# A change to a kernel

A Trainium2 kernel in raw Bass. Each change is traced through the code before it is run; then its result is given, and at the end why.

## The inputs

From the reference program:

~~~python
D_MODEL = 1024
BATCH = 1
SEQ = 1024
DEPTH = 1
DEC_BATCH = 8
DEC_SEQ = 8
PAST_LEN = 4096
PAGE_SIZE = 128
N_HEADS = 8
HEAD_DIM = 64
N_KV_HEADS = 2
GROUP = N_HEADS // N_KV_HEADS
ATTN_DIM = N_HEADS * HEAD_DIM
KV_DIM = N_KV_HEADS * HEAD_DIM
N_IDX_HEADS = 4
IDX_DIM = 64
TOPK_MAX = 256
CONV_DIM = D_MODEL - ATTN_DIM
CONV_WIDTH = 3
MIX_DIM = ATTN_DIM + CONV_DIM
D_FF = 2816
PLE_DIM = 256
ROPE_THETA = 10000.0
RMS_EPS = 1e-6
Q_BLOCK = 128
_SPLITS = (ATTN_DIM, KV_DIM, KV_DIM, N_IDX_HEADS * IDX_DIM, IDX_DIM, N_IDX_HEADS, CONV_DIM, CONV_DIM, CONV_DIM)
PROJ_DIM = ATTN_DIM + 2 * KV_DIM + N_IDX_HEADS * IDX_DIM + IDX_DIM + N_IDX_HEADS + 3 * CONV_DIM
kernel_name = 'hybrid_dsa_shortconv_macaron_step'
_drawn_inputs = setup_inputs
def setup_inputs(seed: int = 0) -> dict:
    key = jax.random.key(seed)
    ks = jax.random.split(key, 32)
    f32 = jnp.float32
    n_pages = PAST_LEN // PAGE_SIZE
    n_pool = (DEC_BATCH * n_pages * 5) // 4
    def nrm(k, shape, scale):
        return jax.random.normal(k, shape, f32) * scale
    def gain(k, shape):
        return 1.0 + 0.05 * jax.random.normal(k, shape, f32)
    page_table = jax.random.permutation(ks[0], n_pool)[:DEC_BATCH * n_pages].reshape(DEC_BATCH, n_pages).astype(jnp.int32)
    return {
        'x_prompt': nrm(ks[1], (BATCH, SEQ, D_MODEL), 1.0),
        'x_sample': nrm(ks[2], (DEC_BATCH, DEC_SEQ, D_MODEL), 1.0),
        'cache_k': nrm(ks[3], (DEPTH, n_pool, PAGE_SIZE, N_KV_HEADS, HEAD_DIM), 1.0),
        'cache_v': nrm(ks[4], (DEPTH, n_pool, PAGE_SIZE, N_KV_HEADS, HEAD_DIM), 1.0),
        'cache_idx_k': nrm(ks[5], (DEPTH, n_pool, PAGE_SIZE, IDX_DIM), 1.0),
        'state_conv': nrm(ks[6], (DEPTH, DEC_BATCH, CONV_WIDTH - 1, CONV_DIM), 1.0),
        'page_table': page_table,
        'p_prompt': nrm(ks[7], (DEPTH, BATCH, SEQ, PLE_DIM), 1.0),
        'p_sample': nrm(ks[8], (DEPTH, DEC_BATCH, DEC_SEQ, PLE_DIM), 1.0),
        'g_ffn1': gain(ks[9], (DEPTH, D_MODEL)),
        'w1_gate': nrm(ks[10], (DEPTH, D_MODEL, D_FF), D_MODEL ** -0.5),
        'w1_up': nrm(ks[11], (DEPTH, D_MODEL, D_FF), D_MODEL ** -0.5),
        'w1_down': nrm(ks[12], (DEPTH, D_FF, D_MODEL), D_FF ** -0.5),
        'g_mix': gain(ks[13], (DEPTH, D_MODEL)),
        'w_in': nrm(ks[14], (DEPTH, D_MODEL, PROJ_DIM), D_MODEL ** -0.5),
        'conv_w': nrm(ks[15], (DEPTH, CONV_WIDTH, CONV_DIM), CONV_WIDTH ** -0.5),
        'w_out': nrm(ks[16], (DEPTH, MIX_DIM, D_MODEL), MIX_DIM ** -0.5),
        'g_ffn2': gain(ks[17], (DEPTH, D_MODEL)),
        'w2_gate': nrm(ks[18], (DEPTH, D_MODEL, D_FF), D_MODEL ** -0.5),
        'w2_up': nrm(ks[19], (DEPTH, D_MODEL, D_FF), D_MODEL ** -0.5),
        'w2_down': nrm(ks[20], (DEPTH, D_FF, D_MODEL), D_FF ** -0.5),
        'g_ple': gain(ks[21], (DEPTH, D_MODEL)),
        'w_ple_gate': nrm(ks[22], (DEPTH, D_MODEL, D_MODEL), D_MODEL ** -0.5),
        'w_ple_proj': nrm(ks[23], (DEPTH, PLE_DIM, D_MODEL), PLE_DIM ** -0.5),
        'g_final': gain(ks[24], (D_MODEL,)),
    }
def setup_inputs(seed=0):
    import zlib
    import numpy as np
    out = dict(_drawn_inputs(seed))
    spreads = {}
    factors = {'g_ffn2': 3.735, 'g_ple': 7.362}
    for name, (base, spread) in spreads.items():
        noise = np.random.default_rng([zlib.crc32(name.encode()), seed]).standard_normal(out[name].shape)
        drawn = base * np.exp(spread * noise) if base else spread * noise
        out[name] = __import__('jax').numpy.asarray(drawn.astype(out[name].dtype))
    for name, factor in factors.items():
        out[name] = (out[name] * factor).astype(out[name].dtype)
    return out
~~~

## The kernel

This version passes the check below. Parts that the changes do not touch are left out, as marked.

~~~python
import numpy as np
import concourse.bass as bass
from concourse import mybir
from contextlib import ExitStack
f32, f32r, bf16, i32 = mybir.dt.float32, mybir.dt.float32r, mybir.dt.bfloat16, mybir.dt.int32
ALU, ACT, AX = mybir.AluOpType, mybir.ActivationFunctionType, mybir.AxisListType
D, FF = 1024, 2816
SEQ, NB, DT = 1024, 8, 8
T = SEQ + NB * DT
KT, FT = D // 128, FF // 128
PAIRS = FT // 2
PAST, PAGE = 4096, 128
PAGES = PAST // PAGE
NPOOL = NB * PAGES * 5 // 4
TOPK = 256
HALF = PAST // 2
HW = HALF + DT
NS = PAST + DT
CH = [(0, 364), (364, 362), (726, 362)]
N_IN, N_OUT, N_PLE = 21, 8, 8
T_K, T_Q, T_V, T_CONV = 3, 4, 8, 9
NEG = -3.0e38
STRUCK = -3.3e38
OFF = -float(2 ** 100)
W_READY = 16 + 1
DVE_LO = {4: 1, 7: 4}
POOL_LO = [kt for kt in range(KT) if kt not in DVE_LO.values()]
def ffn_tail():
    for c in range(3):
        for m in range(KT):
            yield "down", c, m
            if c and m == 1:
                yield "sums", c - 1, 0
            if c and m == 2:
                yield "spread", c - 1, 0
            if c and 3 <= m < 7:
                yield "scale", c - 1, 2 * (m - 3)
                yield "scale", c - 1, 2 * (m - 3) + 1
    yield "sums", 2, 0
    yield "spread", 2, 0
    for kt in range(KT):
        yield "scale", 2, kt
def tile_tail():
    for c in range(3):
        yield "head", c, 0
        if c:
            yield "sums", c - 1, 0
        yield "rest", c, 0
        if c:
            yield "spread", c - 1, 0
            for kt in range(KT):
                yield "scale", c - 1, kt
    yield "sums", 2, 0
    yield "spread", 2, 0
    for kt in range(KT):
        yield "scale", 2, kt
def first_norm():
    for c in range(3):
        for m in range(KT):
            yield "down", c, m
        yield "sums", c, 0
        yield "spread", c, 0
        for kt in range(KT):
            yield "scale", c, kt
def program(nc, x_in, consts_in, ident_in, sel_in, wg_in, ptab_in, rope_in, w_gu, w_d, w_ring, w_pp,
            idx_pages, kv_pages, p_in, y_out, k_out, v_out, ik_out, conv_out, x_spill, idx_flat):
    ctx = ExitStack()
    with ctx:
        def at(name, shape, dt, offset):
            return nc.alloc_sbuf_tensor_at(name, shape, dt, offset=16512 + offset)
        def sem(name):
            return ctx.enter_context(nc.semaphore(name))
# ... lines 73 to 82 left out
        ptab = at("ptab", [1, NB * PAGES], i32, 3584)
# ... lines 84 to 95 left out
        xn_hi = at("xn_hi", [128, KT, T], f32r, 40960)
        xn_lo = at("xn_lo", [128, KT, T], f32r, 75776)
        h_hi = at("h_hi", [128, 2, T], f32r, 135168)
        h_lo = at("h_lo", [128, 2, T], f32r, 143872)
        gu_hi = [at(f"gu_hi{s}", [128, 2, KT, 128], f32r, o) for s, o in enumerate((168960, 110592))]
        gu_lo = [at(f"gu_lo{s}", [128, 2, KT, 128], f32r, o) for s, o in enumerate((177152, 118784))]
# ... lines 102 to 123 left out
        V = at("V", [128, 8, 128], f32, 178688)
# ... lines 125 to 141 left out
        WT = at("WT", [128, 2, 128], f32, 211328)
        kn = at("kn", [128, NB * DT], f32, 212352)
        idxp = [at(f"idxp{s}", [128, 4, 512], f32, 40960 + 8192 * s) for s in range(2)]
        R = [at(f"R{s}", [128, 2, 512], f32, 57344 + 4096 * s) for s in range(2)]
# ... lines 146 to 162 left out
        PT = [at("PT0", [128, 8, 128], f32, 45056), at("PT1", [128, 8, 128], f32, 49152)]
# ... lines 164 to 171 left out
        kv = [at(f"kv{s}", [128, PAGES, 256], f32, 110592 + 32768 * s) for s in range(3)]
# ... lines 173 to 179 left out
        ps = ctx.enter_context(nc.psum_tensor("ps", [128, 8, 512], f32))
# ... lines 181 to 183 left out
        def block_cols(b):
            o = 128 * (b * (b + 1) // 2)
            return scores[:, o:o + 128 * (b + 1)]
        def halves(u):
            return 1 if u // 8 < 4 else 2
        def logits(u):
            k = halves(u)
            return ps[:, 2 * (u % 2):2 * (u % 2) + k, 0:128 * (u // 8 + 1) // k]
# ... lines 192 to 196 left out
        F = []
# ... lines 198 to 218 left out
        kv_loaded = [sem(f"kv_loaded{s}") for s in range(3)]
# ... lines 220 to 228 left out
        def wait(eng, s, v):
            if v > 0:
                eng.wait_ge(s, v)
        def x_final(eng, k, c, m):
            if k == 0:
                eng.wait_ge(x_loaded[c], 16)
            elif k in (1, 3):
                eng.wait_ge(F[k // 2]["acc_done"], 2 + 24 * (PAIRS - 1) + 8 * c + m + 1)
            elif k == 2:
                eng.wait_ge(wo_added, 3 * m + c + 1)
            else:
                eng.wait_ge(ple_done, 3 * m + c + 1)
        def steps_to(k, c, m, tiles):
            return 3 * tiles * k + (3 * m + c + 1 if k in (2, 4) else tiles * c + m + 1)
        def add_square(eng, k, c, m):
            if m == 0:
                return
            o, n = CH[c]
            done = steps_to(k, c, m - 1, KT - 1)
            eng.wait_ge(sq_done, steps_to(k, c, m, KT))
            wait(eng, ssq_done, done - 1)
            eng.tensor_tensor(ssq[:, o:o + n], (sq[k][0] if m == 1 else ssq)[:, o:o + n], sq[k][m][:, o:o + n], ALU.add).then_inc(ssq_done, 1)
        def normed(eng, k, c):
            eng.wait_ge(xn_pool, len(POOL_LO) * (3 * k + c + 1))
            eng.wait_ge(xn_dve, len(DVE_LO) * (3 * k + c + 1))
        block = ctx.enter_context(nc.Block())
        @block.sync
        def _(sp):
            sp.dma_start(x[:, :, 0:CH[0][1]], x_in[:, :, 0:CH[0][1]]).then_inc(x_loaded[0], 16)
            for dst, src in ((consts[:, :], consts_in), (ident[:, :, :], ident_in), (ptab[:, :], ptab_in),
                             (conv_st[:, :, :, :], p_in[1]), (wgt[:, :, :], wg_in)):
                sp.dma_start(dst, src).then_inc(consts_loaded, 16)
            sp.dma_start(hf[:, 0:2, 0:256], sel_in).then_inc(sel_loaded, 16)
            def page_numbers(first):
                return nc.values_load_multi_w_load_instructions(ptab[0:1, bass.ds(first, 8)], engines=(mybir.EngineType.SP,),
                                                                min_val=0, max_val=NPOOL - 1)[1]
            def gather(i, j):
                for r, page in enumerate(page_numbers(i * PAGES + j)):
                    sp.dma_start(idx_flat[bass.ds(i, 1), :, bass.ds(j * PAGE + r * PAGE, PAGE)],
                                 idx_pages[bass.ds(page, 1)]).then_inc(idx_gathered, 16)
            def ffn_loads(f, i, beside):
                with sp.Fori(0, 2) as s:
                    sp.wait_ge(F[f]["gu_ready"], i * 2 + s + 1)
                    sp.dma_start(raw_gu[:, :, :, :], w_gu[f][bass.ds(i * 2 + s, 1)].rearrange("o p a k n -> p (o a) k n")).then_inc(F[f]["gu_loaded"], 16)
                    if beside:
                        gather(i, s * 8)
                with sp.Fori(0, 2) as s:
                    sp.wait_ge(F[f]["d_ready"], i * 2 + s + 1)
                    sp.dma_start(raw_d[:, :], w_d[f][bass.ds(i * 2 + s, 1)].rearrange("o p n -> p (o n)")).then_inc(F[f]["d_loaded"], 16)
                    if beside:
                        gather(i, s * 8 + 16)
# ... lines 280 to 284 left out
            def ring_load(w):
                wait(sp, wi_ready, w - 1)
                sp.dma_start(wraw[w % 2][:, :, :], w_ring[w]).then_inc(wi_loaded[w % 2], 16)
            sp.wait_ge(F[0]["gu_ready"], 1 + 2 * PAIRS)
            ring_load(0)
            ring_load(1)
            for c, (o, n) in enumerate(CH):
                x_final(sp, 1, c, KT - 1)
                sp.dma_start(x_spill[:, :, o:o + n], x[:, :, o:o + n]).then_inc(x_spilled, 16)
            sp.wait_ge(F[0]["down_done"], W_READY + 24 * PAIRS)
            sp.dma_start(rope[:, :, :], rope_in).then_inc(rope_loaded, 16)
            for w in range(2, N_IN):
# ... lines 297 to 300 left out
            sp.dma_start(ik_out, ikT[0:64, :]).then_inc(stored, 16)
            sp.wait_ge(z_free, 3 * T_V + 3)
            sp.dma_start(v_out, vT[:, :]).then_inc(stored, 16)
            sp.wait_ge(z_done, 3 * N_IN)
            sp.wait_ge(idx_gathered, 16 * NB * PAGES)
            def idx_load(kc):
                wait(sp, si_mm, 2 * (kc - 1))
                sp.dma_start(idxp[kc % 2][:, :, :],
                             idx_flat[:, :, kc * 512:kc * 512 + 512].rearrange("(pr b) d k -> (b d) pr k", b=2)).then_inc(idx_loaded[kc % 2], 16)
            for kc in range(8):
                idx_load(kc)
            def kv_load(b):
                with sp.Fori(0, PAGES // 8) as j:
                    for r, page in enumerate(page_numbers(j * 8 + b * PAGES)):
                        sp.dma_start(kv[b % 3][:, bass.ds(j * 8 + r, 1), :], kv_pages[bass.ds(page, 1)].rearrange("o p n -> p o n")).then_inc(kv_loaded[b % 3], 16)
            sp.wait_ge(rope_pool, 5)
            kv_load(0)
            sp.wait_ge(conv_done, 4)
            sp.dma_start(conv_out, conv_new[:, :, :]).then_inc(stored, 16)
            sp.wait_ge(stored, 64)
            sp.wait_ge(o_done, 32)
            sp.wait_ge(qbd_ready, 1)
            for b in range(1, NB):
                if b >= 3:
                    sp.wait_ge(s_pv, b - 2)
                kv_load(b)
            sp.wait_ge(s_pv, NB - 1)
# ... lines 328 to 337 left out
            with sp.Fori(0, PAIRS) as i:
                ffn_loads(1, i, False)
            sp.wait_ge(F[1]["gu_ready"], 1 + 2 * PAIRS)
            ring_load(N_IN + N_OUT)
            ring_load(N_IN + N_OUT + 1)
            sp.wait_ge(F[1]["down_done"], W_READY + 24 * PAIRS)
            sp.dma_start(pe_raw[:, :, :], p_in[0]).then_inc(pe_loaded, 16)
            normed(sp, 3, 2)
# ... lines 346 to 356 left out
        def _(pool):
            nc.gpsimd.memset(ones[:, :], 1.0)
            nc.gpsimd.memset(zero[:, :], 0.0)
            nc.gpsimd.memset(eps[:, :], 1e-6).then_inc(memset_done, 1)
            def norm(k, order):
                for what, c, m in order:
                    o, n = CH[c]
                    if what == "down" and k and m in (2, 4, 6):
                        add_square(nc.gpsimd, k, c, m)
                    elif what == "scale" and m in POOL_LO and k < 4:
                        pool.wait_ge(xn_hi_done, KT * (3 * k + c) + m + 1)
                        nc.gpsimd.tensor_tensor(xn_lo[:, m, o:o + n], sq[k][m][:, o:o + n], xn_hi[:, m, o:o + n].bitcast(f32), ALU.subtract).then_inc(xn_pool, 1)
            def ffn(f):
                s_ = F[f]
                pool.drain().then_inc(s_["gu_ready"], 1)
                pool.drain().then_inc(s_["d_ready"], 1)
                def split_gu(i, s):
                    pool.wait_ge(s_["gu_loaded"], i * 32 + 16 * (s + 1))
                    pool.wait_ge(s_["up_done"], i * 6 + (3 * s + 1))
                    nc.gpsimd.tensor_tensor(gu_hi[s][:, :, :, :], raw_gu[:, :, :, :], zero[:, :].unsqueeze(2).unsqueeze(3).to_broadcast([128, 2, KT, 128]), ALU.add).then_inc(s_["gu_hi_done"], 1)
                    pool.wait_ge(s_["gu_hi_done"], i * 2 + (s + 1))
                    nc.gpsimd.tensor_tensor(gu_lo[s][:, :, :, :], raw_gu[:, :, :, :], gu_hi[s][:, :, :, :].bitcast(f32), ALU.subtract).then_inc(s_["gu_ready"], 1)
                def split_d(i):
                    pool.wait_ge(s_["down_done"], i * 24 + W_READY)
                    for s in range(2):
                        pool.wait_ge(s_["d_loaded"], i * 32 + 16 * (s + 1))
                        nc.gpsimd.tensor_tensor(d_hi[:, s, :], raw_d[:, :], zero[:, :].to_broadcast([128, D]), ALU.add).then_inc(s_["d_hi_done"], 1)
                        pool.wait_ge(s_["d_hi_done"], i * 2 + (s + 1))
                        nc.gpsimd.tensor_tensor(d_lo[:, s, :], raw_d[:, :], d_hi[:, s, :].bitcast(f32), ALU.subtract).then_inc(s_["d_ready"], 1)
                split_gu(0, 0)
                norm(2 * f, tile_tail() if f else first_norm())
                if f == 1:
                    pool.wait_ge(z_done, 3 * (N_IN + N_OUT))
                split_gu(0, 1)
                pool.wait_ge(xn_dve, len(DVE_LO) * (6 * f + 3))
                split_d(0)
                with pool.Fori(1, PAIRS) as i:
                    split_gu(i, 0)
                    split_gu(i, 1)
                    split_d(i)
            def ring_lo(w):
                pool.wait_ge(wi_hi_done, w + 1)
                nc.gpsimd.tensor_tensor(wi_lo[w % 2][:, :, :], wraw[w % 2][:, :, :], wi_hi[w % 2][:, :, :].bitcast(f32), ALU.subtract).then_inc(wi_ready, 1)
# ... lines 400 to 405 left out
            def step(ins, s, count):
                count[0] += 1
                ins.then_inc(s, 1)
                pool.wait_ge(s, count[0])
            rsteps, csteps = [0], [0]
            g = nc.gpsimd
            for t in range(T_K, N_IN):
# ... lines 413 to 426 left out
                if t >= T_CONV and (t - T_CONV) % 3 == 1:
# ... lines 428 to 438 left out
                    for lag in (1, 2):
# ... lines 440 to 442 left out
                        st(g.tensor_tensor(us(yb)[:, :, 0:lag], us(yb)[:, :, 0:lag], cstmp[:, lag - 1, :, 2 - lag:2], ALU.add))
                    pool.drain().then_inc(conv_summed, 1)
                if t >= T_CONV and (t - T_CONV) % 3 == 2:
                    pool.wait_ge(z_free, 3 * t + 3)
# ... lines 447 to 458 left out
            def split(hi, lo, raw, zeros, done):
                g.tensor_tensor(hi, raw, zeros, ALU.add).then_inc(att_hi_done, 1)
                att_parts[0] += 1
                pool.wait_ge(att_hi_done, att_parts[0])
                return g.tensor_tensor(lo, raw, hi.bitcast(f32), ALU.subtract).then_inc(done, 1)
# ... lines 464 to 499 left out
        def _(act):
            A = nc.scalar.activation
# ... lines 502 to 504 left out
            def square(k, c, m):
                o, n = CH[c]
                x_final(act, k, c, m)
                A(sq[k][m][:, o:o + n], x[:, m, o:o + n], ACT.Square).then_inc(sq_done, 1)
            def norm(k, order, step_square):
                for what, c, m in order:
                    o, n = CH[c]
                    if what == step_square:
                        square(k, c, KT - 1 if k in (2, 4) else m)
                    elif what == "sums":
                        act.wait_ge(sums_done, 3 * k + c + 1)
                        A(rstd[:, c % 2, 0, :], ps[:, c, 0:3], ACT.Sqrt, bias=eps[:, :], scale=1.0 / D).then_inc(rms_done, 1)
                    elif what == "scale" and k < 4:
                        act.wait_ge(xnf_done, KT * (3 * k + c) + m + 1)
                        A(xn_hi[:, m, o:o + n], sq[k][m][:, o:o + n], ACT.Copy).then_inc(xn_hi_done, 1)
            def ffn(f):
                s_ = F[f]
                normed(act, 2 * f, 2)
                with act.Fori(0, PAIRS) as i:
                    for s in range(2):
                        for c, (o, n) in enumerate(CH):
                            u = i * 6 + (3 * s + c)
                            act.wait_ge(s_["gate_done"], u + 1)
                            act.wait_ge(s_["hmul_done"], u + 1)
                            A(silu[:, c, 0:n], ps[:, c, 0:n], ACT.Silu).then_inc(s_["silu_done"], 1)
                            act.wait_ge(s_["hmul_done"], u + 4)
                            act.wait_ge(s_["down_done"], i * 24 + (8 * c + 1))
                            A(h_hi[:, s, o:o + n], hf[:, c, 0:n], ACT.Copy).then_inc(s_["h_hi_done"], 1)
            def ring_hi(w):
                act.wait_ge(wi_loaded[w % 2], 16 * (w // 2 + 1))
                if w in (0, N_IN + N_OUT):
                    act.wait_ge(F[w // N_IN]["up_done"], 4 + 6 * PAIRS)
                elif w < N_IN + N_OUT:
                    wait(act, z_done, 3 * (w - 1))
                else:
                    wait(act, pg_done, 3 * (w - 1 - N_IN - N_OUT))
                A(wi_hi[w % 2][:, :, :], wraw[w % 2][:, :, :], ACT.Copy).then_inc(wi_hi_done, 1)
# ... lines 542 to 619 left out
            G = 0
            def pt_evac(u, G):
                nblk = u // 8 + 1
                for o in range(0, nblk, 4):
                    k = min(4, nblk - o)
                    act.wait_ge(tr_done, G + 1)
                    if o == 0:
                        wait(act, pv_done, u - 1)
                    A(PT[u % 2][:, o:o + k, :].rearrange("p a b -> p (a b)"), ps[:, 4 + G % 2, 0:128 * k], ACT.Copy).then_inc(pt_done, 1)
                    G += 1
                return G
            for u in range(65):
# ... lines 632 to 636 left out
                if u >= 1:
                    G = pt_evac(u - 1, G)
# ... lines 639 to 654 left out
            for c, (o, n) in enumerate(CH):
                A(xn_hi[:, 4:8, o:o + n], convf[:, :, o:o + n], ACT.Copy).then_inc(mix_hi, 1)
                if c == 0:
                    act.wait_ge(o_done, 32)
                if c == 2:
                    act.wait_ge(s_o, NB)
                A(xn_hi[:, 0:4, o:o + n], attn[:, :, o:o + n], ACT.Copy).then_inc(mix_hi, 1)
                if c == 0:
                    ring_hi(N_IN + 1)
# ... lines 664 to 674 left out
            def ple_hi(m):
                if m:
                    ring_hi(N_IN + N_OUT + m)
                act.wait_ge(pp_loaded[m % 2], 16 * (m // 2 + 1))
                wait(act, pj_done, 3 * (m - 1))
                A(pp_hi[m % 2][:, :, :], pp_raw[m % 2][:, :, :], ACT.Copy).then_inc(pp_hi_done, 1)
# ... lines 681 to 683 left out
            def sigmoid(m, c):
                o, n = CH[c]
                act.wait_ge(pg_done, 3 * m + c + 1)
                wait(act, pmul_done, 3 * (m - 1) + c + 1)
                A(silu[:, c, 0:n], ps[:, c, 0:n], ACT.Sigmoid).then_inc(sig_done, 1)
# ... lines 689 to 700 left out
        def _(dve):
            v = nc.vector
            dve.wait_ge(consts_loaded, 16 * 5)
            def norm(k, order, add):
                for what, c, m in order:
                    o, n = CH[c]
                    if what in ("down", "rest"):
                        if k:
                            add(c, m)
                        if k == 0:
                            add_square(v, k, c, m)
                        elif k in (2, 4):
                            add_square(v, k, c, KT - 1)
                        elif m in (2, 4, 6):
                            add_square(v, k, c, m - 1)
                        elif m == KT - 1:
                            add_square(v, k, c, m)
                    elif what == "sums":
                        dve.wait_ge(rms_done, 3 * k + c + 1)
                        v.reciprocal(rstd[:, c % 2, 1, :], rstd[:, c % 2, 0, :]).then_inc(recip_done, 1)
                        dve.wait_ge(recip_done, 3 * k + c + 1)
                        for j in range(3):
                            last = v.tensor_scalar(diag[:, j, :], ident[:, 0, :], rstd[:, c % 2, 1, j:j + 1], None, ALU.mult)
                        last.then_inc(diag_done, 1)
                    elif what == "scale":
                        dve.wait_ge(spread_done, 3 * k + c + 1)
                        out = sq[k][m][:, o:o + n] if k < 4 else y[:, m, o:o + n]
                        v.scalar_tensor_tensor(out=out, in0=x[:, m, o:o + n], scalar=gain(k, m),
                                               in1=ps[:, 3 + c, 0:n], op0=ALU.mult, op1=ALU.mult).then_inc(xnf_done, 1)
                        if k < 4 and m in DVE_LO:
                            kt = DVE_LO[m]
                            dve.wait_ge(xn_hi_done, KT * (3 * k + c) + kt + 1)
                            v.tensor_tensor(xn_lo[:, kt, o:o + n], sq[k][kt][:, o:o + n], xn_hi[:, kt, o:o + n].bitcast(f32), ALU.subtract).then_inc(xn_dve, 1)
            def ffn(f):
                s_ = F[f]
                dve.drain().then_inc(s_["hmul_done"], 3)
                dve.drain().then_inc(s_["acc_done"], 2)
                def h_parts(i):
                    for s in range(2):
                        for c, (o, n) in enumerate(CH):
                            u = i * 6 + (3 * s + c)
                            dve.wait_ge(s_["silu_done"], u + 1)
                            dve.wait_ge(s_["up_done"], u + 5)
                            v.tensor_tensor(hf[:, c, 0:n], silu[:, c, 0:n], ps[:, 3 + c, 0:n], ALU.mult).then_inc(s_["hmul_done"], 1)
                            dve.wait_ge(s_["h_hi_done"], u + 1)
                            v.tensor_tensor(h_lo[:, s, o:o + n], hf[:, c, 0:n], h_hi[:, s, o:o + n].bitcast(f32), ALU.subtract).then_inc(s_["h_ready"], 1)
                def add(i, c, m):
                    o, n = CH[c]
                    dve.wait_ge(s_["down_done"], i * 24 + (W_READY + 8 * c + m + 1))
                    v.scalar_tensor_tensor(out=x[:, m, o:o + n], in0=ps[:, 6 + m % 2, 0:n], scalar=0.5,
                                           in1=x[:, m, o:o + n], op0=ALU.mult, op1=ALU.add).then_inc(s_["acc_done"], 1)
                with dve.Fori(0, PAIRS - 1) as i:
                    h_parts(i)
                    for c in range(3):
                        for m in range(KT):
                            add(i, c, m)
                h_parts(PAIRS - 1)
                norm(2 * f + 1, ffn_tail(), lambda c, m: add(PAIRS - 1, c, m))
            count = {}
            def step(ins, s):
                count[id(s)] = count.get(id(s), 0) + 1
                ins.then_inc(s, 1)
                dve.wait_ge(s, count[id(s)])
            norm(0, first_norm(), None)
            dve.wait_ge(sel_ready, 1)
            ffn(0)
            normed(dve, 1, 2)
            dve.wait_ge(rope_loaded, 16)
            for t in range(3):
                z, zs = (tb[0], tb[1]) if t % 2 == 0 else (tb[2], tb[3])
                dst = iqT[:, t, :] if t < 2 else ikT[:, :]
                dve.wait_ge(z_free, 3 * t + 3)
                v.tensor_tensor(z[:, :], z[:, :], rope[:, 0, :], ALU.mult)
                step(v.tensor_tensor(zs[:, :], zs[:, :], rope[:, 1, :], ALU.mult), rope_step)
                v.tensor_tensor(dst, z[:, :], zs[:, :], ALU.add).then_inc(rope_dve, 1)
            dve.wait_ge(iw_done, 1)
# ... lines 777 to 794 left out
            for b in range(2, 8):
                sc = block_cols(b)
                for h in range(4):
                    for o in range(0, 128 * (b + 1), 512):
# ... lines 799 to 801 left out
                        if h == 0:
                            v.tensor_scalar(sc[:, o:o + n], rl[:, q % 2, 0:n], iw[:, b, 0:1], None, ALU.mult).then_inc(idx_acc, 1)
                        else:
                            v.scalar_tensor_tensor(out=sc[:, o:o + n], in0=rl[:, q % 2, 0:n], scalar=iw[:, b, h:h + 1],
# ... lines 806 to 820 left out
            def reach(cand_f, op, out):
                for b in range(2, 8):
                    last = v.tensor_scalar(hit[b - 2][:, :], block_cols(b), cand_f[:, b - 2:b - 1], None, op, ALU.add,
                                           accum_out=out[:, b - 2:b - 1])
                return last
# ... lines 826 to 870 left out
            def o_evac(k):
                dve.wait_ge(pv_done, 2 * k + 2)
                b, g_ = divmod(k, 4)
                wait(dve, o_done, k)
                v.tensor_copy(inv[:, :], ps[:, 6 + k % 2, 128:256]).then_inc(inv_done, 1)
                dve.wait_ge(inv_done, k + 1)
                v.tensor_tensor(attn[:, g_, 128 * b:128 * b + 128], ps[:, 6 + k % 2, 0:128], inv[:, :], ALU.mult).then_inc(o_done, 1)
# ... lines 878 to 899 left out
            def sample_ties():
                st(v.tensor_scalar(Wk[:, :], S0[:, :], tau, None, ALU.is_gt, ALU.add, accum_out=cnt[:, 0:1]))
                st(v.tensor_scalar(eqb[:, :], S0[:, :], tau, None, ALU.is_equal, ALU.add, accum_out=cnt[:, 1:2]))
            def sample_room():
                v.tensor_copy(cnt[0:64, 2:3], cnt[64:128, 0:1])
                v.tensor_copy(cnt[64:128, 2:3], cnt[0:64, 0:1])
                v.memset(cnt[0:64, 3:4], 0.0)
                st(v.tensor_copy(cnt[64:128, 3:4], cnt[0:64, 1:2]))
                st(v.tensor_tensor(cnt[:, 4:5], cnt[:, 0:1], cnt[:, 2:3], ALU.add))
                st(v.tensor_tensor(cnt[:, 4:5], cnt[:, 4:5], cnt[:, 3:4], ALU.add))
                st(v.tensor_scalar(cnt[:, 5:6], cnt[:, 4:5], -1.0, float(TOPK), ALU.mult, ALU.add))
                st(v.tensor_tensor_scan(cum[:, :], eqb[:, :], eqb[:, :], 0.0, ALU.add, ALU.max))
            def sample_mask():
                st(v.scalar_tensor_tensor(out=cum[:, :], in0=cum[:, :], scalar=cnt[:, 5:6], in1=eqb[:, :], op0=ALU.is_le, op1=ALU.mult))
                st(v.tensor_tensor(Wk[:, :], Wk[:, :], cum[:, :], ALU.add))
                v.tensor_scalar(smask[:, :], Wk[:, :], -1.0, -OFF, ALU.add, ALU.mult).then_inc(smask_ready, 1)
            def inverse(u):
                dve.wait_ge(exp_done, u + 1)
                v.reciprocal(ri[:, u % 2:u % 2 + 1], rs[:, u % 2:u % 2 + 1]).then_inc(ri_done, 1)
                dve.wait_ge(ri_done, u + 1)
                wait(dve, pv_done, u - 1)
                v.tensor_scalar(dg[:, u % 2, :], ident[:, 0, :], ri[:, u % 2:u % 2 + 1], None, ALU.mult).then_inc(dg_done, 1)
            beside = {1 + 7 * j // 4: (lambda j=j: sample_bit(j)) for j in range(32)}
            beside.update({57: sample_ties, 59: sample_room, 61: sample_mask})
            for u in range(64):
# ... lines 925 to 932 left out
                dve.wait_ge(smax_done, u + 1)
                v.tensor_scalar(nb[:, s:s + 1], mx[:, s:s + 1], -0.125, None, ALU.mult).then_inc(nb_done, 1)
                if u >= 1:
                    inverse(u - 1)
# ... lines 937 to 942 left out
            def s_out(b):
                dve.wait_ge(s_pv, b + 1)
                wait(dve, s_o, b)
                v.tensor_copy(inv_s[:, :], ps[:, 6 + b % 2, 64:128]).then_inc(s_inv, 1)
                dve.wait_ge(s_inv, b + 1)
                for n in range(2):
                    last = v.tensor_tensor(attn[64 * n:64 * n + 64, :, SEQ + 8 * b:SEQ + 8 * b + 8],
                                           ps[64 * n:64 * n + 64, 6 + b % 2, 32 * n:32 * n + 32].rearrange("p (g t) -> p g t", t=DT),
                                           inv_s[64 * n:64 * n + 64, 32 * n:32 * n + 32].rearrange("p (g t) -> p g t", t=DT), ALU.mult)
                last.then_inc(s_o, 1)
            def s_inverse(b):
                s = b % 2
                dve.wait_ge(s_exp, b + 1)
                v.reciprocal(ri[0:64, s:s + 1], rs[0:64, s:s + 1]).then_inc(s_ri, 1)
                dve.wait_ge(s_ri, b + 1)
                v.tensor_scalar(dg[0:64, s, 0:64], ident[0:64, 0, 0:64], ri[0:64, s:s + 1], None, ALU.mult).then_inc(s_norm, 1)
            dve.wait_ge(smask_ready, 1)
            for b in range(NB):
# ... lines 961 to 973 left out
                dve.wait_ge(s_mx, b + 1)
                v.tensor_scalar(nb[0:64, s:s + 1], mx[0:64, s:s + 1], -0.125, None, ALU.mult).then_inc(s_nb, 1)
                if b >= 1:
                    s_out(b - 1)
            s_inverse(NB - 1)
            s_out(NB - 1)
            for c, (o, n) in enumerate(CH):
                dve.wait_ge(mix_hi, 2 * c + 2)
                v.tensor_tensor(xn_lo[:, 0:4, o:o + n], attn[:, :, o:o + n], xn_hi[:, 0:4, o:o + n].bitcast(f32), ALU.subtract).then_inc(mixa_ready, 1)
            def residual(m, c):
                o, n = CH[c]
                w = N_IN + m
                dve.wait_ge(x_back[m // 2], 16)
                dve.wait_ge(z_done, 3 * w + c + 1)
                v.tensor_tensor(x[:, m, o:o + n], ps[:, (3 * w + c) % 6, 0:n], x[:, m, o:o + n], ALU.add).then_inc(wo_added, 1)
            for m in range(N_OUT - 1):
                for c in range(3):
                    residual(m, c)
                    if m:
                        add_square(v, 2, c, m - 1)
            for c in range(3):
                add_square(v, 2, c, N_OUT - 2)
            norm(2, tile_tail(), lambda c, m: residual(N_OUT - 1, c))
            ffn(1)
            def embed(m, c):
                o, n = CH[c]
                q = 3 * m + c
                dve.wait_ge(sig_done, q + 1)
                dve.wait_ge(pj_done, q + 1)
                v.tensor_tensor(hf[:, c, 0:n], silu[:, c, 0:n], ps[:, 3 + c, 0:n], ALU.mult).then_inc(pmul_done, 1)
                dve.wait_ge(pmul_done, q + 1)
                v.tensor_tensor(x[:, m, o:o + n], x[:, m, o:o + n], hf[:, c, 0:n], ALU.add).then_inc(ple_done, 1)
            for m in range(N_PLE - 1):
                for c in range(3):
                    embed(m, c)
# ... lines 1009 to 1014 left out
        def _(pe):
            mm = nc.tensor.matmul
            def split_mm(out, hi, lo, mhi, mlo, first, last):
                mm(out, hi, mhi, start=first, stop=False)
                mm(out, hi, mlo, start=False, stop=False)
                return mm(out, lo, mhi, start=False, stop=last)
            def norm(k, order, part):
                for what, c, m in order:
                    n = CH[c][1]
                    starts = (0, 128, n - 128)
                    if what == "sums":
                        pe.wait_ge(ssq_done, steps_to(k, c, KT - 2, KT - 1))
                        for j, o in enumerate(starts):
                            o_ = CH[c][0] + o
                            last = mm(ps[:, c, j:j + 1], ssq[:, o_:o_ + 128], ones[:, 0:1], start=True, stop=True)
                        last.then_inc(sums_done, 1)
                    elif what == "spread":
                        pe.wait_ge(diag_done, 3 * k + c + 1)
                        for j, o in enumerate(starts):
                            last = mm(ps[:, 3 + c, o:o + 128], ones[:, :], diag[:, j, :], start=True, stop=True)
                        last.then_inc(spread_done, 1)
                    elif what != "scale" and part:
                        part(what, c, m)
            def ffn(f):
                s_ = F[f]
                def gate_up(i):
                    for s in range(2):
                        pe.wait_ge(s_["gu_ready"], i * 2 + (s + 2))
                        for c, (o, n) in enumerate(CH):
                            if s == 0:
                                normed(pe, 2 * f, c)
                            pe.wait_ge(s_["hmul_done"], i * 6 + (3 * s + c + 1))
                            for a, done in ((0, s_["gate_done"]), (1, s_["up_done"])):
                                for kt in range(KT):
                                    last = split_mm(ps[:, 3 * a + c, 0:n], gu_hi[s][:, a, kt, :], gu_lo[s][:, a, kt, :],
                                                    xn_hi[:, kt, o:o + n], xn_lo[:, kt, o:o + n], kt == 0, kt == KT - 1)
                                last.then_inc(done, 1)
                    pe.wait_ge(s_["d_ready"], i * 2 + 3)
                def down(i, c, m):
                    o, n = CH[c]
                    if m == 0:
                        pe.wait_ge(s_["h_ready"], i * 6 + (3 + c + 1))
                    pe.wait_ge(s_["acc_done"], i * 24 + (8 * c + m + 1))
                    for s in range(2):
                        last = split_mm(ps[:, 6 + m % 2, 0:n], d_hi[:, s, 128 * m:128 * m + 128], d_lo[:, s, 128 * m:128 * m + 128],
                                        h_hi[:, s, o:o + n], h_lo[:, s, o:o + n], s == 0, s == 1)
                    last.then_inc(s_["down_done"], 1)
                with pe.Fori(0, PAIRS - 1) as i:
                    gate_up(i)
                    for c in range(3):
                        for m in range(KT):
                            down(i, c, m)
                gate_up(PAIRS - 1)
                norm(2 * f + 1, ffn_tail(), lambda what, c, m: down(PAIRS - 1, c, m))
            def ring_tile(par, bank0, ready, free):
                ready()
                for c, (o, n) in enumerate(CH):
                    free(c)
                    for kt in range(KT):
                        last = split_mm(ps[:, (bank0 + c) % 6, 0:n], wi_hi[par][:, kt, :], wi_lo[par][:, kt, :],
                                        xn_hi[:, kt, o:o + n], xn_lo[:, kt, o:o + n], kt == 0, kt == KT - 1)
                    last.then_inc(z_done, 1)
            pe.wait_ge(memset_done, 1)
            def ffn_free(f):
                pe.drain().then_inc(F[f]["down_done"], W_READY)
                pe.drain().then_inc(F[f]["up_done"], 4)
            ffn_free(0)
            norm(0, first_norm(), None)
            ffn(0)
            for t in range(3):
                def free(c, t=t):
                    if t == 0:
                        normed(pe, 1, c)
                    wait(pe, z_free, 3 * t + c - 5)
                ring_tile(t % 2, 3 * t, lambda t=t: pe.wait_ge(wi_ready, t + 1), free)
            pe.wait_ge(iw_out, 3)
            for tt in range(9):
                o = 128 * tt if tt < 8 else T - 128
                last = nc.tensor.transpose(ps[:, 6, 32 * tt:32 * tt + 32], iwT[64:96, o:o + 128], ident[64:96, 0, 64:96])
            last.then_inc(iw_done, 1)
            pe.wait_ge(iw_copied, 1)
            pe.wait_ge(rope_dve, 3)
            q = 0
            for b in range(2, 8):
                for h in range(4):
                    for o in range(0, 128 * (b + 1), 512):
# ... lines 1101 to 1103 left out
                        mm(ps[:, 6 + q % 2, 0:n], iqT[p0:p0 + 64, h // 2, 128 * b:128 * b + 128], ikT[p0:p0 + 64, o:o + n],
                           start=True, stop=True).then_inc(idx_mm, 1)
                        q += 1
            pe.wait_ge(wt_done, 1)
# ... lines 1108 to 1132 left out
            def si_logits(kc):
                n = 512 if kc < 8 else DT
                if kc < 8:
                    pe.wait_ge(idx_loaded[kc % 2], 16 * (kc // 2 + 1))
                for gr in range(2):
                    wait(pe, si_relu, 2 * (kc - 2) + gr + 1)
                    for pr in range(2):
                        rhs = idxp[kc % 2][:, 2 * gr + pr, :] if kc < 8 else ikn[:, 2 * gr + pr, :]
                        last = mm(ps[64 * pr:64 * pr + 64, 2 * (kc % 2) + gr, 0:n], iqbd[:, 2 * gr + pr, :], rhs, start=True, stop=True)
                    last.then_inc(si_mm, 1)
# ... lines 1143 to 1171 left out
            G = 0
            qk(0)
            def transpose_probs(u, G):
                b = u // 8
                pe.wait_ge(exp_done, u + 1)
                for o in range(0, b + 1, 4):
                    wait(pe, pt_done, G - 1)
                    for j in range(o, min(o + 4, b + 1)):
                        last = nc.tensor.transpose(ps[:, 4 + G % 2, 128 * (j - o):128 * (j - o) + 128], Sx[u % 2][:, 128 * j:128 * j + 128], ident[:, 0, :])
                    last.then_inc(tr_done, 1)
                    G += 1
                return G
            def pv(u, G):
                b, r = divmod(u, 8)
                g_, n_ = divmod(r, 2)
                pe.wait_ge(pt_done, G)
                wait(pe, o_done, u // 2 - 1)
                for j in range(b + 1):
                    last = mm(ps[64 * n_:64 * n_ + 64, 6 + (u // 2) % 2, 0:128], V[:, j, 64 * n_:64 * n_ + 64], PT[u % 2][:, j, :],
                              start=j == 0, stop=j == b)
                pe.wait_ge(dg_done, u + 1)
                mm(ps[64 * n_:64 * n_ + 64, 6 + (u // 2) % 2, 128:256], ones[:, 0:64], dg[:, u % 2, :], start=True, stop=True).then_inc(pv_done, 1)
            for u in range(65):
                if u < 63:
# ... lines 1196 to 1198 left out
                if u < 64:
                    G = transpose_probs(u, G)
# ... lines 1201 to 1203 left out
            def s_qk(b, chunks):
                for kc in chunks:
# ... lines 1206 to 1215 left out
                    split_mm(out, qs_hi[:, b, :], qs_lo[:, b, :], k_hi, k_lo, True, False)
                    mm(out, sel[64 * half:64 * half + 64, b, :], smask[64 * half:64 * half + 64, o:o + n], start=False, stop=True).then_inc(s_mm, 1)
            def transpose_group(b, gr):
                k = 5 * b + gr
                wait(pe, s_pt, k - 1)
                for j in range(8) if gr < 4 else (0,):
                    o, n = 128 * (8 * gr + j), 128 if gr < 4 else DT
                    last = nc.tensor.transpose(ps[0:n, 4 + k % 2, 64 * j:64 * j + 64], Sa[b % 2][:, o:o + n], ident[0:64, 0, 0:64])
                last.then_inc(s_tr, 1)
            def pv_group(b, gr):
                pe.wait_ge(s_pt, 5 * b + gr + 1)
                for j in range(8 * gr, 8 * gr + 8):
                    last = mm(ps[:, 6 + b % 2, 0:64], kv[b % 3][:, j, 128:256], PTa[(5 * b + gr) % 2][:, j - 8 * gr, :], start=j == 0, stop=False)
                last.then_inc(s_pvg, 1)
            s_qk(0, range(9))
            for b in range(NB):
# ... lines 1232 to 1247 left out
                pe.wait_ge(s_pt, 5 * (b + 1))
                mm(ps[:, 6 + b % 2, 0:64], vn[:, b, :], PTa[(5 * b + 4) % 2][0:DT, 0, :], start=False, stop=True).then_inc(s_pvg, 1)
                pe.wait_ge(s_norm, b + 1)
                mm(ps[:, 6 + b % 2, 64:128], ones[0:64, :], dg[0:64, b % 2, 0:64], start=True, stop=True).then_inc(s_pv, 1)
            pe.wait_ge(s_evac, 9 * NB)
            ffn_free(1)
            def free(c, m):
                if m == 0:
                    pe.wait_ge(mixa_ready, c + 1)
                    pe.wait_ge(mixc_ready, c + 1)
                wait(pe, wo_added, 3 * m + c - 5)
# ... lines 1259 to 1261 left out
            def tile_part(bank, par, what, c):
                o, n = CH[c]
                for kt in range(0, KT // 2) if what == "head" else range(KT // 2, KT):
                    last = split_mm(ps[:, bank, 0:n], wi_hi[par][:, kt, :], wi_lo[par][:, kt, :],
                                    xn_hi[:, kt, o:o + n], xn_lo[:, kt, o:o + n], kt == 0, kt == KT - 1)
                return last
            w_last = N_IN + N_OUT - 1
            pe.wait_ge(wi_ready, w_last + 1)
            def wo_part(what, c, m):
                if what == "head":
                    free(c, N_OUT - 1)
                last = tile_part((3 * w_last + c) % 6, w_last % 2, what, c)
                if what == "rest":
                    last.then_inc(z_done, 1)
            norm(2, tile_tail(), wo_part)
            ffn(1)
            def proj(m, c):
                o, n = CH[c]
                for kt in range(2):
                    last = split_mm(ps[:, 3 + c, 0:n], pp_hi[m % 2][:, kt, :], pp_lo[m % 2][:, kt, :],
                                    pe_hi[:, kt, o:o + n], pe_lo[:, kt, o:o + n], kt == 0, kt == 1)
                last.then_inc(pj_done, 1)
            def gate(m, what, c):
                w = N_IN + N_OUT + m
                if what == "head":
                    if m == 0:
                        normed(pe, 3, c)
                    wait(pe, pmul_done, 3 * (m - 1) + c + 1)
                last = tile_part(c, w % 2, what, c)
                if what == "rest":
                    last.then_inc(pg_done, 1)
# ... lines 1293 to 1303 left out
            def last_part(what, c, m):
                gate(N_PLE - 1, what, c)
                if what == "rest":
                    proj(N_PLE - 1, c)
            norm(4, tile_tail(), last_part)
def kernel(**inputs):
# ... lines 1310 to 1313 left out
    def tokens(prompt, sample, width):
        both = np.concatenate([prompt.reshape(-1, width), sample.reshape(-1, width)])
        return np.ascontiguousarray(both.reshape(T, width // 128, 128).transpose(2, 1, 0))
    def tiles(w):
        return w.reshape(w.shape[0] // 128, 128, -1, 128).transpose(2, 1, 0, 3)
# ... lines 1319 to 1344 left out
    pos = np.concatenate([np.arange(SEQ), np.tile(PAST + np.arange(DT), NB)]).astype(np.float32)
# ... lines 1346 to 1363 left out
    t = {k: nc.dram_tensor("in_" + k, a.shape, mybir.dt.from_np(a.dtype), kind="ExternalInput").ap() for k, a in arrays.items()}
    outs = {"y": (128, KT, T), "k": (128, T), "v": (128, T), "ik": (64, T), "conv": (128, 4, 18)}
    o = {k: nc.dram_tensor("out_" + k, s, f32, kind="ExternalOutput").ap() for k, s in outs.items()}
    x_spill = nc.dram_tensor("x_spill", (128, KT, T), f32, kind="Internal").ap()
    idx_flat = nc.dram_tensor("idx_flat", (NB, 64, PAST), f32, kind="Internal").ap()
# ... lines 1369 to 1381 left out
~~~

## The check

Each version is built for the chip and then run in the instruction-level simulator with its race detector on. The run must end, and the outputs must be finite and agree with the reference within bounds. A version can fail by a data race, a semaphore race, a deadlock, NaN or inf, wrong values, a read of memory that it has not written, or a refusal by the build. The simulator fills memory that was never written with NaN and refuses most reads of bytes that still belong to an earlier tile.

## Change 1, to the kernel above

~~~diff
--- before.py
+++ after.py
@@ -259,8 +259,8 @@
                              (conv_st[:, :, :, :], p_in[1]), (wgt[:, :, :], wg_in)):
                 sp.dma_start(dst, src).then_inc(consts_loaded, 16)
             sp.dma_start(hf[:, 0:2, 0:256], sel_in).then_inc(sel_loaded, 16)
-            def page_numbers(first):
-                return nc.values_load_multi_w_load_instructions(ptab[0:1, bass.ds(first, 8)], engines=(mybir.EngineType.SP,),
+            def page_numbers(first, n=8):
+                return nc.values_load_multi_w_load_instructions(ptab[0:1, bass.ds(first, n)], engines=(mybir.EngineType.SP,),
                                                                 min_val=0, max_val=NPOOL - 1)[1]
             def gather(i, j):
                 for r, page in enumerate(page_numbers(i * PAGES + j)):
@@ -310,9 +310,9 @@
             for kc in range(8):
                 idx_load(kc)
             def kv_load(b):
-                with sp.Fori(0, PAGES // 8) as j:
-                    for r, page in enumerate(page_numbers(j * 8 + b * PAGES)):
-                        sp.dma_start(kv[b % 3][:, bass.ds(j * 8 + r, 1), :], kv_pages[bass.ds(page, 1)].rearrange("o p n -> p o n")).then_inc(kv_loaded[b % 3], 16)
+                with sp.Fori(0, PAGES // 16) as j:
+                    for r, page in enumerate(page_numbers(j * 16 + b * PAGES, 16)):
+                        sp.dma_start(kv[b % 3][:, bass.ds(j * 16 + r, 1), :], kv_pages[bass.ds(page, 1)].rearrange("o p n -> p o n")).then_inc(kv_loaded[b % 3], 16)
             sp.wait_ge(rope_pool, 5)
             kv_load(0)
             sp.wait_ge(conv_done, 4)
@@ -733,7 +733,6 @@
                             v.tensor_tensor(xn_lo[:, kt, o:o + n], sq[k][kt][:, o:o + n], xn_hi[:, kt, o:o + n].bitcast(f32), ALU.subtract).then_inc(xn_dve, 1)
             def ffn(f):
                 s_ = F[f]
-                dve.drain().then_inc(s_["hmul_done"], 3)
                 dve.drain().then_inc(s_["acc_done"], 2)
                 def h_parts(i):
                     for s in range(2):
@@ -761,6 +760,7 @@
                 count[id(s)] = count.get(id(s), 0) + 1
                 ins.then_inc(s, 1)
                 dve.wait_ge(s, count[id(s)])
+            dve.drain().then_inc(F[0]["hmul_done"], 3)
             norm(0, first_norm(), None)
             dve.wait_ge(sel_ready, 1)
             ffn(0)
@@ -993,6 +993,7 @@
                         add_square(v, 2, c, m - 1)
             for c in range(3):
                 add_square(v, 2, c, N_OUT - 2)
+            dve.drain().then_inc(F[1]["hmul_done"], 3)
             norm(2, tile_tail(), lambda c, m: residual(N_OUT - 1, c))
             ffn(1)
             def embed(m, c):
@@ -1035,21 +1036,21 @@
                         last.then_inc(spread_done, 1)
                     elif what != "scale" and part:
                         part(what, c, m)
-            def ffn(f):
+            def ffn(f, between):
                 s_ = F[f]
-                def gate_up(i):
-                    for s in range(2):
+                def product(i, s, c, a, kts):
+                    o, n = CH[c]
+                    if a == 0 and kts[0] == 0:
                         pe.wait_ge(s_["gu_ready"], i * 2 + (s + 2))
-                        for c, (o, n) in enumerate(CH):
-                            if s == 0:
-                                normed(pe, 2 * f, c)
-                            pe.wait_ge(s_["hmul_done"], i * 6 + (3 * s + c + 1))
-                            for a, done in ((0, s_["gate_done"]), (1, s_["up_done"])):
-                                for kt in range(KT):
-                                    last = split_mm(ps[:, 3 * a + c, 0:n], gu_hi[s][:, a, kt, :], gu_lo[s][:, a, kt, :],
-                                                    xn_hi[:, kt, o:o + n], xn_lo[:, kt, o:o + n], kt == 0, kt == KT - 1)
-                                last.then_inc(done, 1)
-                    pe.wait_ge(s_["d_ready"], i * 2 + 3)
+                        pe.wait_ge(s_["hmul_done"], i * 6 + (3 * s + c + 1))
+                    for kt in kts:
+                        last = split_mm(ps[:, 3 * a + c, 0:n], gu_hi[s][:, a, kt, :], gu_lo[s][:, a, kt, :],
+                                        xn_hi[:, kt, o:o + n], xn_lo[:, kt, o:o + n], kt == 0, kt == KT - 1)
+                    if kts[-1] == KT - 1:
+                        last.then_inc(s_["up_done"] if a else s_["gate_done"], 1)
+                def gate_up(i, s, c):
+                    for a in range(2):
+                        product(i, s, c, a, range(KT))
                 def down(i, c, m):
                     o, n = CH[c]
                     if m == 0:
@@ -1059,12 +1060,32 @@
                         last = split_mm(ps[:, 6 + m % 2, 0:n], d_hi[:, s, 128 * m:128 * m + 128], d_lo[:, s, 128 * m:128 * m + 128],
                                         h_hi[:, s, o:o + n], h_lo[:, s, o:o + n], s == 0, s == 1)
                     last.then_inc(s_["down_done"], 1)
-                with pe.Fori(0, PAIRS - 1) as i:
-                    gate_up(i)
+                def gate_up_pair(i, done=(), first=False):
+                    for s in range(2):
+                        for c in range(3):
+                            if s or c not in done:
+                                if first:
+                                    normed(pe, 2 * f, c)
+                                gate_up(i, s, c)
+                    pe.wait_ge(s_["d_ready"], i * 2 + 3)
+                k = 2 * f
+                for c, nxt in between:
+                    normed(pe, k, c)
+                    product(0, 0, c, 0, range(KT // 2))
+                    norm(k, [("sums", nxt, 0)], None)
+                    product(0, 0, c, 0, range(KT // 2, KT))
+                    norm(k, [("spread", nxt, 0)], None)
+                    product(0, 0, c, 1, range(KT))
+                gate_up_pair(0, [c for c, nxt in between], True)
+                for c in range(3):
+                    for m in range(KT):
+                        down(0, c, m)
+                with pe.Fori(1, PAIRS - 1) as i:
+                    gate_up_pair(i)
                     for c in range(3):
                         for m in range(KT):
                             down(i, c, m)
-                gate_up(PAIRS - 1)
+                gate_up_pair(PAIRS - 1)
                 norm(2 * f + 1, ffn_tail(), lambda what, c, m: down(PAIRS - 1, c, m))
             def ring_tile(par, bank0, ready, free):
                 ready()
@@ -1079,8 +1100,8 @@
                 pe.drain().then_inc(F[f]["down_done"], W_READY)
                 pe.drain().then_inc(F[f]["up_done"], 4)
             ffn_free(0)
-            norm(0, first_norm(), None)
-            ffn(0)
+            norm(0, [("sums", 0, 0), ("spread", 0, 0)], None)
+            ffn(0, [(0, 1), (1, 2)])
             for t in range(3):
                 def free(c, t=t):
                     if t == 0:
@@ -1273,8 +1294,8 @@
                 last = tile_part((3 * w_last + c) % 6, w_last % 2, what, c)
                 if what == "rest":
                     last.then_inc(z_done, 1)
-            norm(2, tile_tail(), wo_part)
-            ffn(1)
+            norm(2, list(tile_tail())[:-(KT + 2)], wo_part)
+            ffn(1, [(0, 2)])
             def proj(m, c):
                 o, n = CH[c]
                 for kt in range(2):
~~~

### Trace

1. Hunks, in order.
- `page_numbers(first, n=8)`: count becomes a parameter. `gather` still uses 8.
- `kv_load`: two trips of 16 pages instead of four of 8. Touches `ptab`, `kv[b % 3]`, `kv_loaded`, SP registers.
- DVE `ffn`: loses the drain that adds 3 to `hmul_done`. Two replacements stand before `norm(0, ...)` and before `norm(2, ...)`.
- PE `ffn(f, between)`: `gate_up` is cut into `product`. The first pair's early chunks interleave with `sums` and `spread` of a later chunk. Pair 0 leaves the `Fori`. Banks 0 to 5, `gate_done`, `up_done`, `gu_ready`, `hmul_done`.
- PE calls: `norm(0)` keeps chunk 0 only, with `ffn(0, [(0, 1), (1, 2)])`. `norm(2)` drops its last `KT + 2` entries, with `ffn(1, [(0, 2)])`.

2. `kv_load` indices. For b=0: j=0 reads `ptab` 0..15, j=1 reads 16..31. For b=7, j=1: 16 + 224 = 240, so 240..255 of 256 entries. Destination pages are `j * 16 + r`, 0..15 then 16..31, each once. The DMA order is still ascending, and each call still adds 32 * 16 = 512 to `kv_loaded[b % 3]`. Slot reuse is still held by `sp.wait_ge(s_pv, b - 2)`. Totals and order are unchanged.

3. Do 16 live page values fit SP's registers? Sixteen values plus `j` and address arithmetic are live, against eight before. The register count and the helper's limit are not in the printed lines, and the Trainium skill does not say. Nothing printed refuses it; this remains an unproved risk.

4. Does the shortened PE norm list lose a step? `tile_tail()` ends with `sums 2`, `spread 2` and eight `scale`: ten entries, and `KT + 2` is 10. The remainder ends with head 2, sums 1, rest 2, spread 1, scales of 1. `between` (0, 2) supplies sums 2 and spread 2. For k=0, chunk 0 is explicit, and (0,1), (1,2) supply chunks 1 and 2. Each `sums_done` and `spread_done` gets three increments per k, in chunk order.

5. Is the early `hmul_done` of 3 safe? It used to say that DVE had finished the norm. Now `product(0, 0, 0, 0, ...)` passes `hmul_done >= 1` early, so the protection of banks 0 and 3 must come from `normed(pe, k, 0)`. That needs `xn_pool >= 6 * (3k + 1)` and `xn_dve >= 2 * (3k + 1)`. Each `xn_lo` write follows the matching `xn_hi_done`, which follows `xnf_done` of that tile. All eight DVE reads of `ps[:, 3 + c, 0:n]` are therefore finished. They followed `spread_done`, hence `diag_done`, `recip_done` and `rms_done`, so ACT's Sqrt read of bank c is finished too. Both banks are free.

6. Banks by hand, f=0. After chunk 0 is normed: gate kt 0..3 into bank 0; sums 1 into bank 1; gate kt 4..7 into bank 0; spread 1 into bank 4; up into bank 3. ACT reads bank 1 and DVE reads bank 4 meanwhile, and PE is on 0 and 3. Next, `normed(pe, 0, 1)`: gate in bank 1, sums 2 in bank 2, spread 2 in bank 5, up in bank 4. Step 5's chain applied to chunk 1 frees banks 1 and 4. Then chunk 2 goes through `gate_up_pair` with `normed(pe, 0, 2)` before banks 2 and 5.

7. Does splitting a gate group damage its sum? `start` is `kt == 0` only and `stop` is `kt == KT - 1` only. The intervening `start=True` matmul is in bank `nxt`, not c. The Trainium skill's PSUM page says `first_mm` clears bits only in the 2 KiB bank that it writes, so bank 0's partial survives.

8. Banks for f=1. `w_last` is 28, so `(84 + c) % 6` = c: the last output tile uses banks 0..2, read by `residual`. Tile 27 uses 3..5. Bank 0's residual read precedes chunk 0's last square and the sums, spread and scales that follow it, so `normed(pe, 2, 0)` covers it. Sums 2 into bank 2 waits on `ssq_done`, whose chunk 2 square waits `x_final`, that is `wo_added`. Tile 27's reads of banks 3..5 lie earlier on DVE. Spread 2 then uses bank 5 while up is bank 3.

9. Can a circular wait arise because sums `nxt` now sits behind gate work? Gate needs `gu_ready >= 2`. Pool's `ffn` gives 1 by drain and 2 by `split_gu(0, 0)`, which precedes its own `norm(2 * f, ...)`, and needs only `gu_loaded >= 16` and `up_done >= 1`. `ffn_free(f)` has supplied 4 on PE. SP's first load needs `gu_ready >= 1`. Any SP wait on `xn_pool` of this norm would already have blocked Pool, which splits first. SP lines 328 to 337 are left out and are not guessed at.

10. DVE and ACT side of the same question. For f=0, `first_norm` places scales of chunk 0 before chunk 1's squares on DVE and ACT, so `normed(pe, 0, 0)` needs nothing from sums 1. For f=1, DVE's chunk 0 scales follow rest 1, whose `z_done` PE gives before `ffn(1)`. DVE's drain of `F[1]["hmul_done"]` precedes `norm(2)`, so `>= 1` is met. Had it stayed in `ffn`, PE would have blocked; its move closes that.

11. Counts in pair 0. `up_done` starts at 4; chunks 0, 1, 2 make 5, 6, 7 in order, which DVE's `u + 5` expects. `gate_done` makes 1, 2, 3 for ACT's `u + 1`. With `done` = [0, 1], s=0 does only chunk 2 and s=1 does 0, 1, 2 through `if s or c not in done`. s=1, c=0 waits `gu_ready >= 3` and `hmul_done >= 4`, the first real multiply. Its six gates and six ups are complete. `d_ready >= 3` follows as before.

12. Loop trips: PAIRS is 11. Pair 0 is unrolled with 24 `down`; `Fori(1, 10)` covers 1..9; pair 10 is last. At i=5, c=0, s=0: `gu_ready >= 12`, `hmul_done >= 31`, meaning 28 multiplies; u=30 needs u=27 finished, 3 + 28 = 31. At i=10, s=1, c=2: `gu_ready >= 23` = 1 + 22. `normed` vanishes from later trips, but the levels were already observed.

13. Can early ACT work overtake DVE now that `hmul_done` no longer marks entry to `ffn`? ACT's `normed(act, 2 * f, 2)` waits for all chunks, after every DVE scale. `hf`, which holds the selector at first, is written only by DVE after `dve.wait_ge(sel_ready, 1)`. ACT's h copy needs `hmul_done >= u + 4`, a real multiply. The `silu` address is left out, but its write stays behind the finished norm.

14. Are the early PE operands complete and undisturbed? PE reads `gu_hi[0]`/`gu_lo[0]` after `gu_ready >= 2`, and only columns `o:o + n` of chunk c in `xn_hi`/`xn_lo`. Concurrent ACT, Pool and DVE writes go to other chunks' columns. `gu_hi[1]` is filled after Pool's norm and read only at `gu_ready >= 3`. `diag` is single, but DVE rewrites it only after the prior chunk's `spread_done`.

15. No fault was found. The riskiest new access is the gate write to bank 0 and the up write to bank 3 during a running norm, closed by `normed(pe, k, c)` with `xnf_done` behind it. The residual doubt is the 16 page values held on SP. The forecast is that the version passes.

Verdict before the run: it passes the check (chance of passing: 84 in 100).

### Result

The version passed the check.

## Why change 1 passed

A near version deadlocked:

~~~text
DeadlockException: Deadlock detected!
simulate(): machine quiescent with 76 timeline(s) still parked — deadlock:
  core 0 I-17178: parked on SemWait { wait: SyncWait { sync_type: semaphore, id: 123, ant_name: Some("ffn0_d_ready"), wait_mode: sem_ge_reg, wait_value: None, wait_reg: Some("SP_tmp_424") }, receive_overhead_ns: 0 }
  core 0 I-3807: parked on SemWait { wait: SyncWait { sync_type: semaphore, id: 115, ant_name: Some("xn_hi_done"), wait_mode: sem_ge_imm, wait_value: Some(9), wait_reg: None }, receive_overhead_ns: 35 }
[cut]
~~~

From that version to this one:

~~~diff
--- before.py
+++ after.py
@@ -734,5 +734,4 @@
             def ffn(f):
                 s_ = F[f]
-                dve.drain().then_inc(s_["hmul_done"], 3)
                 dve.drain().then_inc(s_["acc_done"], 2)
                 def h_parts(i):
@@ -762,4 +761,5 @@
                 ins.then_inc(s, 1)
                 dve.wait_ge(s, count[id(s)])
+            dve.drain().then_inc(F[0]["hmul_done"], 3)
             norm(0, first_norm(), None)
             dve.wait_ge(sel_ready, 1)
@@ -994,4 +994,5 @@
             for c in range(3):
                 add_square(v, 2, c, N_OUT - 2)
+            dve.drain().then_inc(F[1]["hmul_done"], 3)
             norm(2, tile_tail(), lambda c, m: residual(N_OUT - 1, c))
             ffn(1)
~~~

The easiest place to break is the first `product(0, 0, 0, 0, range(KT // 2))`. PE now waits `hmul_done >= 1` there before it issues `sums` of chunk 1. The credit of 3 comes from `dve.drain().then_inc(F[0]["hmul_done"], 3)`, which now stands before `norm(0, first_norm(), None)`. The `F[1]` drain stands before `norm(2, ...)` likewise.

In the near version the credit stood inside DVE's `ffn`, after that norm. DVE needs `rms_done >= 2` for chunk 1, ACT needs `sums_done >= 2` first, and PE would issue those sums only after `hmul_done >= 1`. That closes a cycle.

The message fits. The `xn_hi_done` wait for 9 is `KT * (3 * 0 + 1) + 0 + 1`, chunk 1's first tile, most likely Pool's. Pool therefore never reaches `split_d(0)`, and SP is parked on `ffn0_d_ready`. The PE and DVE waits are cut from the message, so the cycle itself is read from the code.

The early credit does not free the banks too soon. `normed(pe, k, c)` requires every `xn_lo` of the chunk, hence every `xnf_done`, so the reads of banks c and 3 + c are finished. That PE finishes matmuls in order and that `start=True` clears bits only in its own bank come from the Trainium skill's TensorE and PSUM pages.

The trace in hindsight. The forecast was right. Step 10 decided liveness: "Had it stayed in `ffn`, PE would have blocked". It says this of `F[1]`; the run shows the same fault for `F[0]`, a case step 10 does not spell out. Steps 5 to 8 closed the bank reuse that the early credit opens. 

Step 3 left the 16 live page values open; the pass settles that for the build and the simulator. Steps 9 and 13 rested partly on left-out lines, SP's waits and the `silu` address; the pass leaves no fault seen there. Nothing was run on a chip.

To carry over. When a consumer's wait moves ahead of work that its producer still needs, check that the initial credit is issued before the producer enters that phase. Then check that another wait still protects the banks which the late credit used to cover.
